# A change to a kernel

A Trainium2 kernel in Tile. Each change is traced through the code before it is run; then its result is given, and at the end why.

## The inputs

From the reference program:

~~~python
D_MODEL = 1024
BATCH = 1
SEQ = 512
DEPTH = 1
CHUNK = 64
EPS = 1e-6
A_HEADS = 8
A_DK = 128
A_DV = 256
CONV_W = 4
B_HEADS = 4
B_DK = 256
B_DV = 512
ROPE_BASE = 10000.0
D_FF = 4 * D_MODEL
A_QK = A_HEADS * A_DK
A_V = A_HEADS * A_DV
B_QK = B_HEADS * B_DK
B_V = B_HEADS * B_DV
IN_SIZES = (A_QK, A_QK, A_V, A_V, A_HEADS, A_HEADS, B_QK, B_QK, B_V, B_V, D_MODEL, D_MODEL)
D_IN = sum(IN_SIZES)
kernel_name = "hybrid_gdn_retention_sandwich_block"
_drawn_inputs = setup_inputs
def setup_inputs(seed: int = 0) -> dict:
    key = jax.random.key(seed)
    ks = jax.random.split(key, 16)
    L = DEPTH
    def nrm(k, shape, fan_in):
        return jax.random.normal(k, shape, jnp.float32) * fan_in ** -0.5
    def gain(k, shape):
        return 1.0 + 0.05 * jax.random.normal(k, shape, jnp.float32)
    x = jax.random.normal(ks[0], (BATCH, SEQ, D_MODEL), jnp.float32)
    dt = jnp.exp(jax.random.uniform(ks[8], (L, A_HEADS), jnp.float32,
                                    minval=math.log(1e-3), maxval=math.log(1e-1)))
    dt_bias = dt + jnp.log(-jnp.expm1(-dt))
    a_log = jnp.log(jax.random.uniform(ks[9], (L, A_HEADS), jnp.float32, minval=1.0, maxval=16.0))
    return {
        "x": x,
        "norm_mix_pre": gain(ks[1], (L, D_MODEL)),
        "norm_mix_post": gain(ks[2], (L, D_MODEL)),
        "norm_mlp_pre": gain(ks[3], (L, D_MODEL)),
        "norm_mlp_post": gain(ks[4], (L, D_MODEL)),
        "w_in": nrm(ks[5], (L, D_MODEL, D_IN), D_MODEL),
        "conv_a": nrm(ks[6], (L, CONV_W, 2 * A_QK + A_V), CONV_W),
        "a_log": a_log,
        "dt_bias": dt_bias,
        "norm_a": gain(ks[7], (L, A_DV)),
        "norm_b": gain(ks[10], (L, B_V)),
        "w_br_a": nrm(ks[11], (L, A_V, D_MODEL), A_V),
        "w_br_b": nrm(ks[12], (L, B_V, D_MODEL), B_V),
        "w_out": nrm(ks[13], (L, D_MODEL, D_MODEL), D_MODEL),
        "w_up": nrm(ks[14], (L, D_MODEL, D_FF), D_MODEL),
        "w_down": nrm(ks[15], (L, D_FF, D_MODEL), D_FF),
    }
def setup_inputs(seed=0):
    import zlib
    import numpy as np
    out = dict(_drawn_inputs(seed))
    spreads = {}
    factors = {}
    for name, (base, spread) in spreads.items():
        noise = np.random.default_rng([zlib.crc32(name.encode()), seed]).standard_normal(out[name].shape)
        drawn = base * np.exp(spread * noise) if base else spread * noise
        out[name] = __import__('jax').numpy.asarray(drawn.astype(out[name].dtype))
    for name, factor in factors.items():
        out[name] = (out[name] * factor).astype(out[name].dtype)
    return out
~~~

## The kernel

This version passes the check below. Parts that the changes do not touch are left out, as marked.

~~~python
import itertools
from contextlib import ExitStack
import numpy as np
import concourse.bass as bass
import concourse.tile as tile
from concourse import mybir
from concourse._compat import with_exitstack
F32 = mybir.dt.float32
F32R = mybir.dt.float32r
I32 = mybir.dt.int32
BF16 = mybir.dt.bfloat16
AF = mybir.ActivationFunctionType
# ... lines 13 to 15 left out
P = 128
T = 512
D = 1024
# ... lines 19 to 38 left out
    same = (s // 64) == (t // 64)
# ... lines 40 to 52 left out
def hybrid_block_kernel(ctx: ExitStack, tc: tile.TileContext, a: dict, out: bass.AP):
# ... lines 54 to 67 left out
    sm = ctx.enter_context(tc.tile_pool(name="sm", bufs=2))
# ... lines 69 to 81 left out
    def weights(src, k0, nk, c0, ncols, keep=None, paced=True):
# ... lines 83 to 86 left out
        load = nc.sync.dma_start(
            raw[:, :n].rearrange("p (k c) -> p k c", k=nk),
            src[k0 * P : (k0 + nk) * P, c0 : c0 + ncols].rearrange("(k p) c -> p k c", p=P),
        )
        pace(load)
        with ExitStack() as behind:
            for mark in marks if i < 9 else ():
                behind.enter_context(tc.issue_after(mark.ins))
            return split_weights(raw, n, nk, keep, ahead[0] if i >= 6 else 0)
    latest = [None]
    def pace(load):
# ... lines 98 to 107 left out
        with tc.issue_after(load.ins):
# ... lines 109 to 115 left out
    def add_block():
        dst, src, _ = later_adds.pop(0)
        tc.keep_in_program_order(nc.gpsimd.dma_start(dst, src, accum_op=ALU.add))
# ... lines 119 to 253 left out
    def token_product(quarters, tokens=(0, 1)):
        pinned = []
        def product(pss, x, ks, wts, first):
            wh, wl = wts
            xh, xl = quarters[x]
            for t in tokens:
                tt = slice(t * P, (t + 1) * P)
                for kk in range(2):
                    k = 2 * ks + kk
                    lhs, rhs = (xh[:, k, tt], xl[:, k, tt]), (wh[:, kk, :], wl[:, kk, :])
                    tick(1536)
                    for i in range(3):
                        m = nc.tensor.matmul(
                            pss[t], lhs[i // 2], rhs[i % 2],
                            start=first and k + i == 0, stop=k + i == 5, skip_group_check=not first,
                        )
                        if pinned:
                            tc.keep_in_program_order(m)
                        pinned.append(m)
        return product
    def feature_major(src, xs, c0, ncols, kts, krow0=0, keeps=None, kept=None):
        nf = ncols // P
        pss = [psm.tile([P, xs[0].shape[2]], F32, tag="mm", name="mm") for _ in range(nf)]
        step = 1024 // ncols
        for k0 in range(0, kts, step):
            i = k0 // step
            if keeps is None or i not in kept:
                got = weights(src, krow0 + k0, step, c0, ncols, keeps and keeps[i])
                if keeps:
                    kept[i] = got
            wh, wl = kept[i] if keeps else got
            for f in range(nf):
                fs = slice(f * P, (f + 1) * P)
                for kk in range(step):
                    kt = k0 + kk
                    mm3(
                        pss[f],
                        (wh[:, kk, fs], wl[:, kk, fs]),
                        (xs[0][:, kt, :], xs[1][:, kt, :]),
                        kt == 0,
                        kt == kts - 1,
                    )
        return pss
    def token_major(src, lhs, c0, kts, krow0=0):
        pss = [psm.tile([P, T], F32, tag="mm", name="mm") for _ in range(4)]
        for k0 in range(0, kts, 2):
            wh, wl = weights(src, krow0 + k0, 2, c0, 512)
            for t in range(4):
                tt = slice(t * P, (t + 1) * P)
                for kk in range(2):
                    kt = k0 + kk
                    mm3(
                        pss[t],
                        [x[:, tt] for x in lhs(kt)],
                        (wh[:, kk, :], wl[:, kk, :]),
                        kt == 0,
                        kt == kts - 1,
                    )
        return pss
    def x_tile(kt):
        return [x[:, kt, :] for x in xs]
    def rsqrt(xv, n, name):
        yi = sm.tile([P, n], I32, tag=f"rs_i{n}", name="rs_i")
        y = sm.tile([P, n], F32, tag=f"rs_{name}", name="rs_y")
        t = sm.tile([P, n], F32, tag=f"rs_t{n}", name="rs_t")
        nc.vector.tensor_scalar(yi, xv.bitcast(I32), 1, None, ALU.logical_shift_right)
        nc.vector.tensor_scalar(y.bitcast(I32), yi, -1, 1597463007, ALU.mult, ALU.add)
        for _ in range(3):
            nc.vector.scalar_tensor_tensor(t, y, -0.5, y, ALU.mult, ALU.mult)
            nc.vector.tensor_tensor(t, t, xv, ALU.mult)
            nc.vector.scalar_tensor_tensor(y, t, 1.5, y, ALU.add, ALU.mult)
        return y
    def split_from(ps, hi, lo, scale):
        nc.scalar.activation(hi, ps, AF.Copy, scale=scale)
        nc.vector.scalar_tensor_tensor(lo, ps, scale, hi, ALU.mult, ALU.subtract)
    cmat = cp.tile([P, 2 * P], F32, name="cmat")
    ident, tri = cmat[:, 0:P], cmat[:, P : 2 * P]
    ab = cp.tile([P, 16], F32, name="ab")
    ones = cp.tile([P, P], F32, name="ones")
    vecs = cp.tile([P, 18], F32, name="vecs")
    convw = cp.tile([P, P], F32, name="convw")
    na, nb = vecs[:, 0:2], vecs[:, 2:18]
    def transpose(ps, src):
        nc.tensor.transpose(ps, src, ident)
    xs = [act.tile([P, 8, T], F32R, tag="actT", name="actT") for _ in range(2)]
    eg = cp.tile([P, 4, 8], F32, name="eg")
    neg_eg = cp.tile([P, 4, 8], F32, name="neg_eg")
    egl = cp.tile([P, 4, 8], F32, name="egl")
    beta = cp.tile([P, 4, 8], F32, name="beta")
    neg_g = cp.tile([P, 4, 8], F32, name="neg_g")
    def root_steps(v):
        y, t = (sm.tile([P, 1], F32, tag=n, name=n) for n in ("nr_y", "nr_t"))
        return y, (
            lambda: nc.scalar.activation(y, v, AF.Sqrt, scale=-2.0),
            lambda: nc.vector.reciprocal(y, y),
            lambda: nc.vector.scalar_tensor_tensor(t, y, y, v, ALU.mult, ALU.mult),
            lambda: nc.vector.scalar_tensor_tensor(y, t, 1.5, y, ALU.add, ALU.mult),
        )
    def root_of_minus_half(v, pin=lambda ins: ins):
        y, steps = root_steps(v)
        for step in steps:
            pin(step())
        return y
    def rows_to_features(xn, t, dst):
        tt = slice(t * P, (t + 1) * P)
        for half in range(2):
            ps = psx.tile([P, 4, P], F32, tag="dl", name="tr", bufs=3)
            for kk in range(4):
                k = half * 4 + kk
                transpose(ps[:, kk, :], xn[:, k * P : (k + 1) * P])
            ks = slice(half * 4, half * 4 + 4)
            nc.scalar.copy(dst[0][:, ks, tt], ps)
            nc.vector.tensor_tensor(dst[1][:, ks, tt], ps, dst[0][:, ks, tt], ALU.subtract)
    forms = ExitStack()
    pf = forms.enter_context(tc.tile_pool(name="pf", bufs=1))
    class Halves:
        def __init__(self, n, tiles):
            self.n, self.tiles = n, tiles
        def __getitem__(self, key):
            p, n, *rest = key
            i = (n.start if isinstance(n, slice) else n) // self.n
            o = i * self.n
            n = slice(n.start - o, n.stop - o) if isinstance(n, slice) else n - o
            return self.tiles[i][(p, n, *rest)]
    def two_halves(pool, name, tag, n, width):
        return Halves(n, [
            pf.tile([P, 2048], F32, tag=tag, name=name)[:, : n * width].rearrange("p (n w) -> p n w", n=n),
            pool.tile([P, n, width], F32, name=name),
        ])
    delta_rule = ExitStack()
    pa = delta_rule.enter_context(tc.tile_pool(name="pa", bufs=1))
    kf = two_halves(pa, "kf", "f0", 4, T)
    kd = two_halves(pa, "kd", "f1", 12, P)
    rt = two_halves(pa, "rt", "f2", 16, P)
    rinv = pa.tile([P, 32], F32, name="rinv")
    br = pa.tile([P, 32], F32, name="br")
    brd = pa.tile([P, 32], F32, name="brd")
    for i in range(2):
        nc.gpsimd.memset(rt.tiles[i], 0.0)
    with tc.tile_pool(name="xp", bufs=2) as xp:
        warm = xp.tile([P, T], BF16, name="warm", bufs=1)
        nc.vector.memset(warm, 0.0)
        nc.vector.memset(ones, 1.0)
        first = xp.tile([1, 1], F32, name="first", bufs=1)
        nc.scalar.activation(first, ones[0:1, 0:1], AF.Sqrt)
        nc.scalar.dma_start(cmat[:, 0:P], a["c_mat"][:, 0:P])
        nrow = xp.tile([8, P], F32, name="nrow", bufs=1)
        nc.scalar.dma_start(nrow, a["norm_mix_pre"][0].rearrange("(k c) -> k c", c=P))
        pw = psm.tile([P, T], F32, tag="mm", name="warm")
        def keep_warm(n):
            for _ in range(n):
                tc.keep_in_program_order(nc.tensor.matmul(pw, warm[:, 0:P], warm, start=True, stop=True))
        k_acc = cp.tile([P, 4, D], F32R, tag="acc", name="keep")
        kept = [(k_acc[:, 2 * i, :], k_acc[:, 2 * i + 1, :]) for i in range(2)]
        for _ in range(2):
            w = act.tile([P, 2, D], F32R, tag="og", name="keep")
            kept.append((w[:, 0, :], w[:, 1, :]))
        xts, raws = [], []
        for pair in range(2):
            for t in (2 * pair, 2 * pair + 1):
                xt = xp.tile([P, D], F32, tag="x", name="x", bufs=4)
                nc.sync.dma_start(xt, x_d[t * P : (t + 1) * P, :])
                xts.append(xt)
            for j in (2 * pair, 2 * pair + 1):
                raw = xp.tile([P, 1024], F32, tag="kraw", name="kraw", bufs=4)
                nc.sync.dma_start(
                    raw.rearrange("p (k c) -> p k c", k=2),
                    w_in[2 * j * P : (2 * j + 2) * P, OFF_KA : OFF_KA + 512].rearrange("(k p) c -> p k c", p=P),
                )
                raws.append(raw)
                next(loads)
        pin = tc.keep_in_program_order
        keep_warm(8)
        wf = xp.tile([P, 8], F32, name="wf", bufs=1)
        pv = psx.tile([P, 4, P], F32, tag="dl", name="tr", bufs=3)
        pin(nc.tensor.transpose(pv[:, 0, 0:8], nrow, ident[0:8, 0:8]))
        pin(nc.vector.tensor_copy(wf, pv[:, 0, 0:8]))
        keep_warm(10)
        def squares(t):
            v = xp.tile([P, 1], F32, tag="xv", name="xv")
            junk = xp.tile([P, D], BF16, tag="junk", name="junk")
            pin(nc.scalar.activation(junk, xts[t], AF.Square, accum_out=v))
            return v
        def rstd(v, into=None):
            pin(nc.vector.tensor_scalar(v, v, -0.5 / D, -0.5 * EPS, ALU.mult, ALU.add))
            return root_of_minus_half(v, (lambda ins: into.append(pin(ins))) if into is not None else pin)
# ... lines 440 to 505 left out
        with tc.issue_after(later_in.ins):
# ... lines 507 to 526 left out
        with ExitStack() as behind:
            for mark in marks:
                behind.enter_context(tc.issue_after(mark.ins))
# ... lines 530 to 568 left out
    class Clock:
# ... lines 570 to 573 left out
        def matmul(self, *args, **kwargs):
            m = tc.keep_in_program_order(nc.tensor.matmul(*args, **kwargs))
# ... lines 576 to 581 left out
        def transpose(self, ps, src, by=None):
            tc.keep_in_program_order(nc.tensor.transpose(ps, src, ident if by is None else by))
            self.now += 0.109
        def vector(self, us, after=0.0):
# ... lines 586 to 590 left out
        def done(self, name, after=0.0):
            self.events[name] = self.now + after
        def start(self, chain, after=0.0):
# ... lines 594 to 598 left out
        def step(self, item):
            try:
                w = next(item[1])
                item[0] = w if isinstance(w, str) else self.now + w
            except StopIteration:
                self.chains.remove(item)
        def run(self, fillers):
            fillers = list(fillers)
            current = None
            while True:
                due = [c for c in self.chains if self.ready(c[0]) <= self.now]
                if due:
                    self.step(min(due, key=lambda c: self.ready(c[0])))
# ... lines 612 to 634 left out
    def product_features(src, xs, c0, ncols, kts, krow0, finish):
        nf = ncols // P
        pss = [psm.tile([P, T], F32, tag="mm", name="mm") for _ in range(nf)]
        step = 1024 // ncols
        for k0 in range(0, kts, step):
            clock.vector(1.2)
            wh, wl = weights(src, krow0 + k0, step, c0, ncols)
            for f in range(nf):
                fs = slice(f * P, (f + 1) * P)
                for kk in range(step):
# ... lines 645 to 650 left out
                    if kk + 1 < step:
                        yield
                if k0 + step == kts:
                    finish(f, pss[f])
                yield
    def product_tokens(src, c0, kts, finish):
        pss = [psm.tile([P, T], F32, tag="mm", name="mm") for _ in range(4)]
        for k0 in range(0, kts, 2):
            clock.vector(1.2)
            wh, wl = weights(src, k0, 2, c0, 512)
# ... lines 661 to 681 left out
    def small_chain():
# ... lines 683 to 693 left out
        with tc.high_priority(SMALL_PRIO):
# ... lines 695 to 707 left out
            tc.keep_in_program_order(nc.scalar.activation(ea, ab[:, 0:8], AF.Exp))
# ... lines 709 to 733 left out
        for g4 in range(2):
            gb = pa2.tile([P, 16, P], F32, tag="vt", name="gb", bufs=2)
            rows = g_d[16 * g4 : 16 * g4 + 16].rearrange("n t -> (n t)")
            nc.gpsimd.dma_start(gb.rearrange("p n t -> p (n t)"), rows.partition_broadcast(P))
# ... lines 738 to 748 left out
            clock.done(f"decay{g4}", DECAY_US + 5 * g4)
# ... lines 750 to 760 left out
    class Rows2:
        def __init__(self, parts):
            self.parts = parts
        def __getitem__(self, key):
            p, t, cs = key
            return self.parts[t // 2][p, t % 2, cs]
    class Rows:
        def __init__(self, rows, feature):
            self.rows, self.feature = rows, feature
        def __call__(self, t):
            return self.rows(t)
    def conv_silu(ps, ch, y, th=None):
        def tap(j):
            return convw[:, j * 32 + ch : j * 32 + ch + 1]
        with tc.high_priority(CONV_PRIO):
# ... lines 776 to 779 left out
            if th is None:
                with tc.issue_after(exps[-1].ins):
# ... lines 782 to 790 left out
    def sum_squares(pt, dst):
        for c in range(4):
            junk = sm.tile([P, 480], BF16, tag="junk", name="junk", bufs=1)[:, :P]
# ... lines 794 to 819 left out
    def ya_filler(g2):
        def make():
# ... lines 822 to 847 left out
            clock.done(f"ya{g2}")
        return make
    with delta_rule:
        mt = acc_tile = None
        ssks = [pa2.tile([P, 16], F32, name=f"ssk{g4}") for g4 in range(2)]
        def key_tile(h, ps, th=None):
# ... lines 854 to 859 left out
            clock.done(f"key{h}", TOK_US)
        def keys_chain(g4):
# ... lines 862 to 891 left out
            clock.done(f"mt{g4}")
        rn_all = []
        def base_inverse():
# ... lines 895 to 939 left out
            clock.done("inverse", INV_US)
        def double_blocks():
# ... lines 942 to 987 left out
            clock.done("doubled")
        vts, qfs, rqs, rows_of, ogs, zzs = {}, {}, {}, {}, {}, {}
        def value_chain(g2, f, pss):
# ... lines 991 to 994 left out
            early = g2 < 2 and f % 2
            if not early:
                yield from clock.bank()
            pt = to_tokens(vt[:, f].rearrange("p c n -> p (c n)"), chain_bank if early else token_bank)
            if not early:
# ... lines 1000 to 1005 left out
            clock.done(f"v{g2}{f}", clock.vector(0.7, 0.2) + VT_US)
        def query_chain(g2, pss):
# ... lines 1008 to 1014 left out
            for hh in range(2):
# ... lines 1016 to 1020 left out
                for c in range(4):
                    cs = slice(c * P, (c + 1) * P)
                    clock.matmul(pk[:, c, :], kf[:, h, cs], qf[:, hh, cs], start=True, stop=True)
# ... lines 1024 to 1030 left out
            clock.done(f"q{g2}")
# ... lines 1032 to 1050 left out
        def gate_filler(g2):
            def make():
                zz = zzs[g2] = pa2.tile([P, 4, T], F32, tag="zz", name="zz")
                def finish(t, ps):
                    with tc.issue_after(exps[-1].ins):
                        nc.scalar.activation(zz[:, t, :], ps, AF.Silu)
                yield from product_tokens(w_in, OFF_ZA + g2 * 512, 8, finish)
                clock.done(f"z{g2}", 1.0)
            return make
        def late_gates_filler():
# ... lines 1061 to 1117 left out
            clock.done("z2", 2.0)
# ... lines 1119 to 1123 left out
            clock.done("z3", 2.0)
        def recurrence(g2):
# ... lines 1126 to 1129 left out
            for c in range(4):
                cs = slice(c * P, (c + 1) * P)
                nn = [4 * (h0 + hh) + c for hh in range(2)]
                vx = vt[:, :, c, :]
                hs = [slice(0, 2), slice(2, 4)]
                if c:
                    ks = chain_bank()
                    for hh in range(2):
                        clock.matmul(ks[:, hs[hh], :], kf[:, h0 + hh, cs], state[:, hs[hh], :], start=True, stop=True)
                    with tc.high_priority(REC_PRIO):
                        for hh in range(2):
                            nc.vector.scalar_tensor_tensor(
                                vx[:, hs[hh], :], ks[:, hs[hh], :], neg_eg[:, c, h0 + hh : h0 + hh + 1], vx[:, hs[hh], :],
# ... lines 1143 to 1146 left out
                    for hh in range(2):
                        clock.matmul(qs[:, hs[hh], :], qf[:, hh, cs], state[:, hs[hh], :], start=True, stop=True)
                    yield KS_US - (clock.now - t1)
                px = chain_bank()
                for hh in range(2):
                    clock.matmul(px[:, hs[hh], :], rt[:, nn[hh], :], vx[:, hs[hh], :], start=True, stop=True)
                vn = pa2.tile([P, 4, P], F32, tag="vn", name="vn")
                with tc.high_priority(REC_PRIO):
                    for w, scale in ((vx, brd), (vn, br))[c == 3 :]:
                        for hh in range(2):
                            nc.scalar.activation(w[:, hs[hh], :], px[:, hs[hh], :], AF.Copy, scale=scale[:, nn[hh] : nn[hh] + 1])
                yield PX_US
                if c < 3:
                    pc = chain_bank()
                    for hh in range(2):
                        clock.matmul(pc[:, hs[hh], :], kd[:, 3 * (h0 + hh) + c, :], vx[:, hs[hh], :], start=True, stop=True)
                    with tc.high_priority(REC_PRIO):
                        if c:
                            for hh in range(2):
                                nc.vector.scalar_tensor_tensor(
                                    state[:, hs[hh], :], state[:, hs[hh], :], egl[:, c, h0 + hh : h0 + hh + 1], pc[:, hs[hh], :],
# ... lines 1168 to 1172 left out
                if c:
                    with tc.high_priority(OUT_PRIO):
                        for hh in range(2):
                            nc.scalar.activation(
                                vx[:, hs[hh], :], qs[:, hs[hh], :], AF.Copy, scale=eg[:, c, h0 + hh : h0 + hh + 1]
                            )
                po = chain_bank()
                for hh in range(2):
                    clock.matmul(po[:, hs[hh], :], dall[:, nn[hh], :], vn[:, hs[hh], :], start=True, stop=True)
# ... lines 1182 to 1186 left out
                for hh in range(2):
                    junk = sm.tile([P, 480], BF16, tag="junk", name="junk", bufs=1)[:, :256].rearrange("p (a n) -> p a n", a=2)
                    nc.scalar.activation(
                        junk, vx[:, hs[hh], :], AF.Square, accum_out=sso[:, 4 * hh + c : 4 * hh + c + 1]
# ... lines 1191 to 1199 left out
        def gate_chain(g2):
# ... lines 1201 to 1211 left out
            clock.done(f"gate{g2}")
# ... lines 1213 to 1229 left out
            clock.done(f"og{g2}")
# ... lines 1231 to 1267 left out
        for step in first_keys_filler():
            while any(clock.ready(c[0]) <= clock.now for c in clock.chains):
                clock.step(next(c for c in clock.chains if clock.ready(c[0]) <= clock.now))
# ... lines 1271 to 1299 left out
    with tc.tile_pool(name="pb", bufs=1) as pb_:
# ... lines 1301 to 1333 left out
        def scores(h, rows):
# ... lines 1335 to 1337 left out
            og = features(h - 1, rows) if rows else None
# ... lines 1339 to 1346 left out
            done = 0
            for i in range(4):
# ... lines 1349 to 1363 left out
                sh, sl = sall[:, done : done + n2], sall[:, done + n2 : done + 2 * n2]
                done += 2 * n2
# ... lines 1366 to 1369 left out
        def features(h, rows):
            return gated_features(rows, lambda f: nb[:, 4 * h + f : 4 * h + f + 1])
        def outputs(h, scs):
# ... lines 1373 to 1381 left out
            ss = pb_.tile([P, 4], F32, tag="oss", name="oss")
            for j in range(4):
# ... lines 1384 to 1394 left out
                nc.scalar.activation(tmp("osq"), ps, AF.Square, accum_out=ss[:, j : j + 1])
            v = pb_.tile([P, 4], F32, tag="ov", name="ov")
            nc.vector.tensor_scalar(v, ss, 1.0 / 512, EPS, ALU.mult, ALU.add)
            rstd = rsqrt(v, 4, "b")
            for t in range(4):
                nc.scalar.mul(o[:, t, :], o[:, t, :], rstd[:, t : t + 1])
# ... lines 1401 to 1411 left out
        rows = None
        for h in range(4):
            scs, og = scores(h, rows)
# ... lines 1415 to 1432 left out
            rows = outputs(h, scs)
        og = features(3, rows)
# ... lines 1435 to 1439 left out
        def gate_b(t, half, src):
            hs = slice(half * 512, half * 512 + 512)
            tb = gates[t // 2][:, t % 2, hs]
# ... lines 1443 to 1447 left out
            nc.vector.tensor_tensor(m, m, ya[t // 2][:, t % 2, hs], ALU.add)
# ... lines 1449 to 1457 left out
        for pair in (1, 0):
            pss = [[psm.tile([P, T], F32, tag="mm", name="mm") for _ in range(2)] for _ in range(2)]
            for i in range(2):
                t = 2 * pair + i
                tt = slice(t * P, (t + 1) * P)
                for half in range(2):
                    hs = slice(half * 512, half * 512 + 512)
                    for kt in range(4):
                        mm3(
                            pss[i][half], [o[:, kt, tt] for o in og], [w[:, 0, hs] for w in kept[kt]], kt == 0, kt == 3
                        )
                    m = gates[pair][:, i, hs]
                    total = pss[i][half]
                    if t < 2:
                        rest, total = ya[t // 2][:, t % 2, hs], acc_rows(t, half)
# ... lines 1473 to 1485 left out
    with tc.tile_pool(name="pm", bufs=1) as pm:
        rows_in = []
        def broadcast_row(vec, tag):
            w = pm.tile([P, D], F32, tag=tag, name=tag)
# ... lines 1490 to 1494 left out
        hn = [pm.tile([P, 8, T], F32R, tag=f"hn{i}", name="hn") for i in range(2)]
        def row_tiles(src, lhs, krow0, keeps, done, order):
            kept = {}
            for tiles in order:
                pss = [[psm.tile([P, T], F32, tag="mm", name="mm") for _ in range(2)] for _ in tiles]
                def product(i, half, kt):
                    wh, wl = kept[kt]
                    hs = slice(half * 512, half * 512 + 512)
                    mm3(pss[i][half], lhs(kt, tiles[i]), (wh[:, 0, hs], wl[:, 0, hs]), kt == 0, kt == 7)
                if len(tiles) == 2:
                    for kt in range(8):
                        if kt == 6 and len(raw_pools) == 1:
                            raw_pools.append((pm, "raw"))
# ... lines 1508 to 1515 left out
                for i, t in enumerate(tiles):
                    done(t, pss[i])
        hss = [slice(half * 512, half * 512 + 512) for half in range(2)]
        def norm_halves(parts):
            ss = sm.tile([P, 2], F32, tag="nh_s", name="nh_s")
            v = sm.tile([P, 2], F32, tag="nh_v", name="nh_v")
            for half, (p, then) in enumerate(parts):
                junk = pm.tile([P, 512], BF16, tag="junk", name="junk")
                nc.scalar.activation(junk, p, AF.Square, accum_out=ss[:, half : half + 1])
                then(half)
            nc.vector.tensor_scalar(v[:, 0:1], ss[:, 0:1], -0.5 / D, -0.5 * EPS, ALU.mult, ALU.add)
            nc.vector.scalar_tensor_tensor(v[:, 1:2], ss[:, 1:2], -0.5 / D, v[:, 0:1], ALU.mult, ALU.add)
            return root_of_minus_half(v[:, 1:2])
        def add_normed(t, parts, w, order=(0, 1)):
            fw = pm.tile([P, D], F32, tag="ym", name="fw", bufs=4)
            def weigh(i):
                half = order[i]
                nc.vector.tensor_tensor(fw[:, hss[half]], parts[half], w[:, hss[half]], ALU.mult)
            y = norm_halves([(parts[half], weigh) for half in order])
            for half in range(2):
                x = x2[:, t, hss[half]]
                nc.vector.scalar_tensor_tensor(x, fw[:, hss[half]], y, x, ALU.mult, ALU.add)
            return fw
# ... lines 1539 to 1548 left out
        def s4_keep():
            return [halves(pm.tile([P, 4, T], F32R, tag="s4", name="keep"))]
        def mix_done(t, ps):
            xn = add_normed(t, ps, wpost)
            y = norm_halves([(x2[:, t, hs], lambda half: None) for hs in hss])
            for half in range(2):
                hs = hss[half]
                nc.vector.scalar_tensor_tensor(xn[:, hs], x2[:, t, hs], y, wmlp[:, hs], ALU.mult, ALU.mult)
            rows_to_features(xn, t, hn)
        keeps = [None] * 3 + og_keeps() + s4_keep() + four_keeps(pm, "r4")
# ... lines 1559 to 1576 left out
        class Squares:
            def __init__(self, grp):
                self.r = pm.tile([P, 2, 2, 4, 256], F32, tag="r4", name="r4")
                og = [act.tile([P, 2, 4, 256], F32R, tag="og", name="ffq") for _ in range(2)]
                a2 = act.tile([P, 2, 2, 4, 256], F32R, tag="actT", name="ffq")
                self.a2 = a2
                self.dst = {
                    "11": [og[0][:, 0], og[0][:, 1]],
                    "12": [a2[:, 0, 0], a2[:, 1, 0]],
                    "22": [a2[:, 0, 1], a2[:, 1, 1]],
                }
                s23 = act.tile([P, 2, 2, 4, 256], F32R, tag="actT", name="ffq")
                s4 = pm.tile([P, 2, 4, 256], F32R, tag="s4", name="ffq")
                for i, s in enumerate((og[1], s23[:, 0], s23[:, 1], s4)):
                    self.dst[f"s{i + 1}"] = [s[:, 0], s[:, 1]]
            def fs(self, name, f):
                return [w[:, f : f + 2, :] for w in self.dst[name]]
            def take(self, kh, f, ps, th=None):
                r = self.r[:, kh, :, f, :]
                if th is not None:
                    square_relu(ps, r[:, th], None if th else [w[:, f, :] for w in self.dst["11"]])
                elif kh:
                    square_relu(
                        ps.rearrange("p (h t) -> p h t", h=2), r, [self.a2[:, i, :, f, :] for i in range(2)]
                    )
                else:
                    square_relu(ps.rearrange("p (h t) -> p h t", h=2), r, None)
                    split(r[:, 0], [w[:, f, :] for w in self.dst["11"]])
            def first_sums(self, f):
                fs = slice(f, f + 2)
                r11, r21, r22 = self.r[:, 0, 0, fs, :], self.r[:, 0, 1, fs, :], self.r[:, 1, 1, fs, :]
                nc.vector.tensor_tensor(r22, r21, r22, ALU.subtract)
                nc.vector.tensor_tensor(r21, r11, r21, ALU.subtract)
                nc.vector.tensor_tensor(r11, r22, r11, ALU.subtract)
                self.sums_mark = split(r11, self.fs("s2", f))[0]
            def other_sums(self, f, last):
                r, fs = self.r[:, :, :, f : f + 2, :], lambda name: self.fs(name, f)
                for name in ("s1", "s4", "s3") if last else ("s1", "s3", "s4"):
                    if name == "s4":
                        nc.vector.tensor_tensor(r[:, 1, 0], r[:, 1, 0], r[:, 0, 0], ALU.add)
                    split(r[:, int(name != "s3"), int(name != "s4")], fs(name))
        def seven_down(grp, x):
            src = w_down[grp * D : (grp + 1) * D, :]
            plain, summed = block_products(src, down_sums[grp], token_product(x))
            def add(th, ch, parts, op=ALU.add, new=False, prio=400):
                with tc.high_priority(prio):
                    for t in range(2):
                        dst = facc[:, 2 * th + t, hss[ch]]
                        if not new or grp:
                            nc.vector.tensor_tensor(dst, dst, parts[t], op)
                        elif op is ALU.add:
                            nc.scalar.copy(dst, parts[t])
                        else:
                            nc.scalar.mul(dst, parts[t], -1.0)
            a = bank(psx)
            plain(a, "11", 0, 0, True)
            add(0, 0, a, new=True, prio=100)
            b = bank(psm)
            plain(b, "12", 1, 0, True)
            add(0, 0, b, prio=0)
            c = bank(psm)
            def s1():
                summed(c, "s1", 1, True)
                add(1, 1, c, new=True)
            def s2():
                summed(a, "s2", 2, False)
                add(0, 1, a, ALU.subtract, new=True)
            def s3():
                summed(a, "s3", 3, False)
                add(1, 1, a, ALU.subtract)
            for step in (s1, s2) if grp == 3 else (s2, s1, s3):
                step()
            plain(c, "s4", 1, 512, False)
            add(0, 1, c, prio=0)
            if grp < 3:
                summed(a, "22", 4, False)
                add(1, 0, a, new=True)
                return
            early = []
            for t in range(2):
                rows = Finish(t)
                for half in range(2):
                    rows.columns(512 * half, 512)
                rows.y = root_of_minus_half(rows.v[:, 1:2])
                early.append(rows)
            ws = {}
            for name, i in (("s3", 3), ("22", 4)):
                kept = pm.tile([P, 8, T], F32R, tag=f"hn{i // 4}", name="keep").rearrange("p k t -> p (k t)")
                for ks in range(2):
                    hi, lo = (kept[:, 1024 * h : 1024 * h + 1024] for h in (2 * ks, 2 * ks + 1))
                    ws[name, ks] = split_weights(down_sums[3].raw(i, ks), 1024, 2, (hi, lo))
            r, q = [Finish(2 + t) for t in range(2)]
            full, cols = slice(0, 512), (slice(0, 256), slice(256, 512))
            def last(t, c, pss, name, first):
                for ks in range(2):
                    wts = [w[:, :, c] for w in ws[name, ks]]
                    token_product(x, (t,))(pss, name, ks, wts, first)
            def add(t, c, ps, half, op=ALU.add):
                dst = facc[:, 2 + t, hss[half]][:, c]
                return nc.vector.tensor_tensor(dst, dst, ps[:, c], op)
            pin = tc.keep_in_program_order
            last(0, full, a, "s3", False)
            with tc.high_priority(400):
                add(0, full, a[0], 1, ALU.subtract)
                add(0, full, a[0], 0)
            r.columns(512, 512)
# ... lines 1683 to 1699 stand in the diff
            last(1, cols[1], (None, e[:, cols[1]]), "22", True)
# ... lines 1701 to 1724 stand in the diff
                return nc.vector.tensor_tensor(self.fw[:, cs], facc[:, self.t, cs], wpost[:, cs], ALU.mult)
            def mean(self):
                i, v = self.done, self.v
                s, self.done = self.ss[:, i : i + 1], i + 1
                if i:
                    return nc.vector.scalar_tensor_tensor(
                        v[:, i : i + 1], s, -0.5 / D, v[:, i - 1 : i], ALU.mult, ALU.add
                    )
                return nc.vector.tensor_scalar(v[:, 0:1], s, -0.5 / D, -0.5 * EPS, ALU.mult, ALU.add)
            def columns(self, c0, n):
# ... lines 1735 to 1745 stand in the diff
                pin(nc.vector.scalar_tensor_tensor(x, self.fw[:, cs], self.y, x, ALU.mult, ALU.add))
                eng.dma_start(self.rows[:, cs], x)
        up_keeps, kept = four_keeps(pm, "facc") + four_keeps(act, "actT"), {}
        for grp in range(4):
            sq = Squares(grp)
            for th in (None,) if grp else (1, 0):
                tt = slice(0, T) if th is None else slice(256 * th, 256 * th + 256)
                pss = feature_major(
                    w_up, [h[:, :, tt] for h in hn], grp * 1024, 512, 8, 0, None if grp else up_keeps, kept
                )
                for f in range(4):
                    sq.take(0, f, pss[f], th)
            if not grp:
                facc = pm.tile([P, 4, D], F32, tag="facc", name="facc")
            for f in (0, 2):
                pss = feature_major(w_up, hn, grp * 1024 + 512 + f * P, 256, 8)
                with tc.high_priority(150):
                    for i in range(2):
                        sq.take(1, f + i, pss[i])
                    sq.first_sums(f)
                sq.other_sums(f, grp == 3)
            if grp == 2:
                for t in range(2):
                    with tc.issue_after(latest[0].ins):
                        nc.sync.dma_start(out[0, t * P : (t + 1) * P, :], x2[:, t, :])
            seven_down(grp, sq.dst)
_INS = [
    "x", "norm_mix_pre", "norm_mix_post", "norm_mlp_pre", "norm_mlp_post", "w_in", "conv_a", "a_log",
    "dt_bias", "norm_a", "norm_b", "w_br_a", "w_br_b", "w_out", "w_up", "w_down",
]
def kernel(**inputs):
    import concourse.bacc as _bacc
    from concourse.bass_utils import run_bass_kernel_spmd as _run
    nc = _bacc.Bacc("TRN2", target_bir_lowering=False, num_devices=1)
    given = {name: np.ascontiguousarray(inputs[name]) for name in _INS}
    given.update(shape_constants())
    arrays, aps = {}, {}
    for name, v in given.items():
        arrays[f"in_{name}_dram"] = v
        aps[name] = nc.dram_tensor(
            f"in_{name}_dram", v.shape, mybir.dt.from_np(v.dtype), kind="ExternalInput"
        ).ap()
    out = nc.dram_tensor("out_0_dram", (1, T, D), F32, kind="ExternalOutput").ap()
    with tile.TileContext(nc) as tc:
        hybrid_block_kernel(tc, aps, out)
    r = _run(nc, [arrays], core_ids=[0])
    return r.results[0]["out_0_dram"]
~~~

## The check

Each version is built for the chip and then run in the instruction-level simulator with its race detector on. The run must end, and the outputs must be finite and agree with the reference within bounds. A version can fail by a data race, a semaphore race, a deadlock, NaN or inf, wrong values, a read of memory that it has not written, or a refusal by the build. The simulator fills memory that was never written with NaN and refuses most reads of bytes that still belong to an earlier tile. Tile gives a tile its slot at its first write; tiles of one tag take their slots in the order in which the code first writes them, while other ready work may be reordered; a deadlock over slots is found when the kernel is built. The race detector takes semaphore waits and drains, with what follows from them, as order. Queue order serves between TensorE's matmuls and transposes, except in the row-tile case below; on another engine it does not order a compute instruction's write after an earlier compute instruction's read, whatever the distance. It also counts as data races, when nothing orders them, two engines on one PSUM bank and 32-partition quadrant, reads included; two matmuls from different row tiles of one tiling mode into one bank and quadrant; and two Pool instructions in which different Q7 cores both read or both write the same 16 partitions, the cores being counted from each operand's start partition. A wait on an engine's compute instruction covers its earlier compute instructions. Most reads of SBUF or PSUM bytes last written under another tensor's name are refused, padding included.

## Change 1, to the kernel above

~~~diff
--- before.py
+++ after.py
@@ -1683,17 +1683,20 @@
             d = psm.tile([P, T], F32, tag="mm", name="mm")
             last(0, full, (d, None), "22", True)
             pin(add(0, full, d, 0))
-            early[0].store_sums()
+            early[0].store_sum(0)
             pin(r.square(0, 512))
             pin(r.weigh(0, 512))
             pin(r.mean())
             r.y = root_of_minus_half(r.v[:, 1:2], pin)
-            early[1].store_sums()
+            early[0].store_sum(512)
+            r.store(512, 512, nc.sync, pin)
             last(1, full, a, "s3", False)
             pin(add(1, full, a[1], 1, ALU.subtract))
             pin(add(1, cols[1], a[1], 0))
             pin(q.square(512, 512))
-            r.store(512, 512, nc.sync, pin)
+            for c0 in (0, 512):
+                early[1].store_sum(c0)
+            r.store(0, 512, nc.sync, pin)
             pin(q.weigh(512, 512))
             pin(q.mean())
             e = psm.tile([P, T], F32, tag="mm", name="mm")
@@ -1701,24 +1704,27 @@
             last(1, cols[0], (None, a[1][:, cols[0]]), "22", False)
             pin(add(1, cols[1], e, 0))
             pin(q.square(256, 256))
+            pin(add(1, cols[0], a[1], 0))
+            pin(q.square(0, 256))
             pin(q.weigh(256, 256))
             pin(q.mean())
-            r.store(0, 512, nc.sync, pin)
-            pin(add(1, cols[0], a[1], 0))
-            pin(q.square(0, 256))
+            pin(q.mean())
+            q.y, steps = root_steps(q.v[:, 2:3])
+            pin(steps[0]())
             pin(q.weigh(0, 256))
-            pin(q.mean())
-            q.y = root_of_minus_half(q.v[:, 2:3], pin)
+            for step in steps[1:]:
+                pin(step())
             for c0, n, eng in ((512, 512, nc.scalar), (256, 256, nc.sync), (0, 256, nc.scalar)):
                 q.store(c0, n, eng, pin)
         class Finish:
             def __init__(self, t):
                 self.t, self.fw = t, pm.tile([P, D], F32, tag="ym", name="fw", bufs=4)
                 self.ss, self.v = (pm.tile([P, 3], F32, tag=n, name=n, bufs=4) for n in ("fi_s", "fi_v"))
-                self.done, self.rows = 0, out[0, t * P : (t + 1) * P, :]
+                self.done, self.squared, self.rows = 0, 0, out[0, t * P : (t + 1) * P, :]
             def square(self, c0, n):
                 junk = pm.tile([P, 512], BF16, tag="junk", name="junk")
-                f, s = facc[:, self.t, c0 : c0 + n], self.ss[:, self.done : self.done + 1]
+                f, s = facc[:, self.t, c0 : c0 + n], self.ss[:, self.squared : self.squared + 1]
+                self.squared += 1
                 return nc.scalar.activation(junk[:, :n], f, AF.Square, accum_out=s)
             def weigh(self, c0, n):
                 cs = slice(c0, c0 + n)
@@ -1735,11 +1741,11 @@
                 self.square(c0, n)
                 self.weigh(c0, n)
                 self.mean()
-            def store_sums(self):
-                for hs in hss:
-                    fw = self.fw[:, hs]
-                    tc.keep_in_program_order(nc.scalar.mul(fw, fw, self.y))
-                    nc.gpsimd.dma_start(self.rows[:, hs], fw, accum_op=ALU.add)
+            def store_sum(self, c0):
+                cs = slice(c0, c0 + 512)
+                fw = self.fw[:, cs]
+                tc.keep_in_program_order(nc.scalar.mul(fw, fw, self.y))
+                nc.gpsimd.dma_start(self.rows[:, cs], fw, accum_op=ALU.add)
             def store(self, c0, n, eng, pin):
                 cs = slice(c0, c0 + n)
                 x = x2[:, self.t, cs]
~~~

### Trace

1. Hunks in order.
 - Around `d`: `early[0].store_sums()` becomes `store_sum(0)`. `store_sum(512)` now follows `r.y = root_of_minus_half(...)`. `r.store(512, 512, ...)` moves up before `last(1, full, a, "s3", False)`. `early[1]`'s two sums move down behind `q.square(512, 512)`, and `r.store(0, 512, ...)` follows them. Touched: `fw` tiles (tag "ym"), root tiles (tags "nr_y", "nr_t"), rows of `out`, `x2`.
 - Around `e`: the `cols[0]` add and `q.square(0, 256)` move before `weigh(256, 256)`. Two `mean()` calls run together. The root is opened into `root_steps`, with `weigh(0, 256)` after step 0.
 - `Finish`: a new counter `squared` indexes `ss` in `square`, while `done` still indexes it in `mean`.
 - `store_sums` becomes `store_sum(c0)`, one 512-column half per call.

2. Counters. Does each `mean` read the column that its `square` wrote?
 - For `early[t]`, `columns` does square, weigh, mean twice: squared 0→1 and done 0→1, then 1→2 and 1→2. `v[:, 1:2]` is complete.
 - `r` does `columns(512, 512)`, then `square(0, 512)` into `ss[:, 1:2]`, and `mean` makes `v[:, 1:2]`.
 - `q` does square(512) into ss0, and mean makes v0 from it. Square(256) goes into ss1 and square(0) into ss2. The two means then make v1 = ss1 term + v0 and v2 = ss2 term + v1.
 `root_steps(q.v[:, 2:3])` reads v2 after its write. Three columns suffice for the `[P, 3]` tiles, and no column is read unwritten.

3. Moved add. `pin(add(1, cols[0], a[1], 0))` reads `a[1][:, 0:256]` and updates `facc[:, 3, 0:256]`. The matmuls writing that region, `last(1, cols[0], (None, a[1][:, cols[0]]), "22", False)`, are still traced before it, and `square(0, 256)` is traced after it. Tile's RAW tracking gives the waits. `add(1, cols[1], a[1], 0)` read the other columns earlier, and the bank tracker keeps TensorE and VectorE apart on that bank. The values are the same sums.

4. Slices of `store_sum`. `hss` was 0:512 and 512:1024, and `cs = slice(c0, c0 + 512)` for 0 and 512 gives the same two. Each half is scaled once by `self.y` and added once. The rows of `out` for t = 0, 1 were written at `grp == 2` by `nc.sync.dma_start`, and the accumulating DMAs depend on that through the same DRAM bytes. Both halves of `early[0]` and `early[1]` are covered. The accumulate keeps float32 on both sides and issues from gpsimd, the one engine that the Trainium skill's DMA page allows for it.

5. `fw` slots. Tag "ym" has bufs=4, and four Finish objects (two early, r, q) are live. Their slots come from earlier tiles whose readers are all traced before. "fi_s" and "fi_v" also have four each. Later reads of `early[1].fw` do not need any of these slots back. Closed.

6. Root slots. `y, t = (sm.tile([P, 1], F32, tag=n, name=n) for n in ("nr_y", "nr_t"))` gives no bufs, so it uses the pool's: `tc.tile_pool(name="sm", bufs=2)`. Tag "nr_y" thus has two slots. First writes in the last group come in this order:
 - `early[0].y`: slot A.
 - `early[1].y`: slot B.
 - `r.y`: needs A or B, whichever comes free.
 - `q.y`: needs whichever slot is free by then.
 A slot frees when every accessor of its tile is done. Who reads `early[0].y` last?

7. Before the change, the last readers of `early[0].y` were the two `nc.scalar.mul(fw, fw, self.y)` in `early[0].store_sums()`, both traced ahead of `r.y = root_of_minus_half(...)`. Slot A was free by then. `early[1].store_sums()` came after `r.y` but before `q.y`, which matched slot B. The old placement fits two slots exactly.

8. After the change the text runs:
 `early[0].store_sum(0)` → mul reading `early[0].y`.
 `pin(r.square(0, 512))`, `pin(r.weigh(0, 512))`, `pin(r.mean())`.
 `r.y = root_of_minus_half(r.v[:, 1:2], pin)` → its first step, `nc.scalar.activation(y, v, AF.Sqrt, scale=-2.0)`, is the first write of `r.y`.
 `early[0].store_sum(512)` → another mul reading `early[0].y`.
 So slot A cannot be released before the second mul, while the Sqrt needs a slot.

9. Can slot B serve instead? `early[1].y` is last read by `for c0 in (0, 512): early[1].store_sum(c0)`, later still, after `q.square(512, 512)`. Slot B is also held past the Sqrt. Both slots are occupied when `r.y` asks.

10. Can the scheduler move the second mul ahead of the Sqrt? It is issued through `tc.keep_in_program_order(nc.scalar.mul(fw, fw, self.y))`. The Sqrt passes through `pin`, bound as `pin = tc.keep_in_program_order` in `seven_down`, and `root_of_minus_half` calls `pin(step())` for each step. Both are ScalarE instructions held in program order, Sqrt first. The mul therefore waits for the Sqrt to be placed, the Sqrt waits for a release of "nr_y", and that release waits for the mul. The cycle is closed on every schedule. The muls on `early[1]` are pinned later too, so they give no way out.

11. Remaining root tiles. `nr_t` is first written by a VectorE step and has no reader beyond its own chain, so it recycles freely. `q.y` comes after both `early[1]` sums, so slot B would have served it. In the open-coded root, `weigh(0, 256)` writes `q.fw` columns 0:256 and neither reads nor writes `y`, so placing it between Sqrt and reciprocal is harmless. `r.store(512, 512, ...)` and `r.store(0, 512, ...)` each follow `r.y` and the matching weigh, at columns 512:1024 and 0:512.

12. Weighing. Counters, sums, slices and PSUM order hold. The fault is the slot cycle over "nr_y": two buffers, two live early roots, and a third root pinned ahead of a pinned reader of the first. It is certain and met at the build's scheduling, before any simulation could show another fault. The forecast is a deadlock over slots reported by the build.

Verdict before the run: it deadlocks (chance of passing: 4 in 100).

### Result

The version deadlocked.

~~~text
DeadlockException: Deadlock detected!
Tile nr_y_11068 (needed by I-11070, InstActivation from kernel.py::347) is waiting for a slot of tag 'nr_y' (without tag= or offset=, a tile's tag is its name) of pool 'sm' (bufs=2); all of that tag's slots are held by nr_y_10983, nr_y_11000.
If the tiles on a line above must be live at the same time, raise bufs= for their tag or give some of them another tag.
  line 1795, in kernel: with tile.TileContext(nc) as tc:
~~~

## Trying a fix

Steps 8 to 10 found it: `nr_y_11068`, first written by I-11070, is `r.y`; holders `nr_y_10983` and `nr_y_11000` are the two early roots, with `bufs=2`. A repair that keeps this pinned order needs a third home; column 2 of `r.v`, unused, supplies one without more SBUF.

~~~diff
--- before.py
+++ after.py
@@ -342,6 +342,8 @@
     beta = cp.tile([P, 4, 8], F32, name="beta")
     neg_g = cp.tile([P, 4, 8], F32, name="neg_g")
-    def root_steps(v):
-        y, t = (sm.tile([P, 1], F32, tag=n, name=n) for n in ("nr_y", "nr_t"))
+    def root_steps(v, y=None):
+        if y is None:
+            y = sm.tile([P, 1], F32, tag="nr_y", name="nr_y")
+        t = sm.tile([P, 1], F32, tag="nr_t", name="nr_t")
         return y, (
             lambda: nc.scalar.activation(y, v, AF.Sqrt, scale=-2.0),
@@ -350,6 +352,6 @@
             lambda: nc.vector.scalar_tensor_tensor(y, t, 1.5, y, ALU.add, ALU.mult),
         )
-    def root_of_minus_half(v, pin=lambda ins: ins):
-        y, steps = root_steps(v)
+    def root_of_minus_half(v, pin=lambda ins: ins, y=None):
+        y, steps = root_steps(v, y)
         for step in steps:
             pin(step())
@@ -1688,5 +1690,5 @@
             pin(r.weigh(0, 512))
             pin(r.mean())
-            r.y = root_of_minus_half(r.v[:, 1:2], pin)
+            r.y = root_of_minus_half(r.v[:, 1:2], pin, r.v[:, 2:3])
             early[0].store_sum(512)
             r.store(512, 512, nc.sync, pin)
~~~

`r.y` no longer asks for an `nr_y` slot. The next request is `q.y`, whose Sqrt follows both pinned readers of `early[0].y`, so that slot is free. `r` uses only columns 0 and 1 of its three for means, so column 2 is disjoint, and the space total stays the same. The remaining risk is another ordering cycle or race that the build stopped short of showing; none appears in the printed order. Chance of passing: 90 in 100.

The patched version passed the check.

The run confirms that with `r.y` in column 2 of `r.v` the build finds slots for all roots and the check passes; the patched version was not run on a chip. The patch cures the fault, adds no pin, and keeps the split sums and earlier stores of the change. It gives up the separate tile for `r.y`, which now shares one with the means. The change's other hunks passed only together.

## Why change 1 failed

The message shows a tile that cannot take a slot while all slots of its tag are held; by the check's rules Tile gives the slot at the tile's first write. When no other slot can come free, a pinned first write must therefore not stand ahead of a pinned reader on the same engine whose tile has to give up the slot.

In the passing kernel `early[0].store_sums()` ran both muls before `r.y` was opened, so one slot was free.

On a chip. The build stops while the instructions are being ordered, so no program exists and nothing reaches a chip.

The trace in hindsight. The trace's forecast was right. Steps 8 to 10 decided it: they placed the pinned Sqrt between the two muls on `early[0]`, ruled out the second slot, and closed the escape by reordering. The failing build stopped before any run could test the counters, slices and PSUM order of steps 2 to 4. The patched version left those parts unchanged and passed.

To carry over. When a change moves a reader of a small pooled tile past the first write of a later tile of the same tag, count the tiles still to be read at that write against `bufs`. Then check whether the reader can still be placed before that write: pinning both in program order on one engine, as here, or a dependency of the reader on the write, removes the scheduler's way out.
